# A change to a kernel

A Trainium2 kernel in Tile. Each change is traced through the code before it is run; then its result is given, and at the end why.

## The inputs

From the reference program:

~~~python
D_MODEL = 1024
BATCH = 1
SEQ = 1024
DEPTH = 1
N_META = 16
BLOCK = 128
WINDOW = 128
HEAD_DIM = 64
A_HEADS = D_MODEL // 256
A_V_DIM = 2 * HEAD_DIM
A_WIDTH = A_HEADS * A_V_DIM
B_HEADS = D_MODEL // 128
B_KV_HEADS = max(1, B_HEADS // 4)
B_GROUP = B_HEADS // B_KV_HEADS
B_WIDTH = B_HEADS * HEAD_DIM
D_FF = -(-8 * D_MODEL // (3 * 256)) * 256
EPS = 1e-6
QA_W = A_HEADS * 2 * HEAD_DIM
KA_W = A_HEADS * 2 * HEAD_DIM
VA_W = A_WIDTH
QB_W = B_WIDTH
KB_W = B_KV_HEADS * HEAD_DIM
VB_W = B_KV_HEADS * HEAD_DIM
GATE_W = D_MODEL
PROJ_W = QA_W + KA_W + VA_W + QB_W + KB_W + VB_W + 2 * GATE_W
kernel_name = "hybrid_diffattn_swa_gated_encoder"
_drawn_inputs = setup_inputs
def setup_inputs(seed: int = 0) -> dict:
    key = jax.random.key(seed)
    ks = jax.random.split(key, 20)
    def w(k, shape, fan_in):
        return jax.random.normal(k, shape, jnp.float32) * (fan_in ** -0.5)
    def gain(k, shape):
        return 1.0 + 0.02 * jax.random.normal(k, shape, jnp.float32)
    return {
        "x": jax.random.normal(ks[0], (BATCH, SEQ, D_MODEL), jnp.float32),
        "meta_tokens": jax.random.normal(ks[1], (N_META, D_MODEL), jnp.float32),
        "norm_mix": gain(ks[2], (DEPTH, D_MODEL)),
        "w_in": w(ks[3], (DEPTH, D_MODEL, PROJ_W), D_MODEL),
        "lambda_q1": 0.1 * jax.random.normal(ks[4], (DEPTH, HEAD_DIM), jnp.float32),
        "lambda_k1": 0.1 * jax.random.normal(ks[5], (DEPTH, HEAD_DIM), jnp.float32),
        "lambda_q2": 0.1 * jax.random.normal(ks[6], (DEPTH, HEAD_DIM), jnp.float32),
        "lambda_k2": 0.1 * jax.random.normal(ks[7], (DEPTH, HEAD_DIM), jnp.float32),
        "subln_gain": gain(ks[8], (DEPTH, A_V_DIM)),
        "sink_logits": 0.5 * jax.random.normal(ks[9], (DEPTH, B_HEADS), jnp.float32),
        "w_branch_a": w(ks[10], (DEPTH, A_WIDTH, D_MODEL), A_WIDTH),
        "w_branch_b": w(ks[11], (DEPTH, B_WIDTH, D_MODEL), B_WIDTH),
        "w_out": w(ks[12], (DEPTH, D_MODEL, D_MODEL), D_MODEL),
        "norm_ffn": gain(ks[13], (DEPTH, D_MODEL)),
        "w_ff_gate": w(ks[14], (DEPTH, D_MODEL, D_FF), D_MODEL),
        "w_ff_up": w(ks[15], (DEPTH, D_MODEL, D_FF), D_MODEL),
        "w_ff_down": w(ks[16], (DEPTH, D_FF, D_MODEL), D_FF),
        "norm_final": gain(ks[17], (D_MODEL,)),
    }
def setup_inputs(seed=0):
    import zlib
    import numpy as np
    out = dict(_drawn_inputs(seed))
    spreads = {}
    factors = {'norm_mix': 3.231,
     'lambda_k1': 3.904,
     'lambda_q2': 4.143,
     'subln_gain': 6.242,
     'sink_logits': 64.0,
     'norm_ffn': 3.974,
     'norm_final': 8.264}
    for name, (base, spread) in spreads.items():
        noise = np.random.default_rng([zlib.crc32(name.encode()), seed]).standard_normal(out[name].shape)
        drawn = base * np.exp(spread * noise) if base else spread * noise
        out[name] = __import__('jax').numpy.asarray(drawn.astype(out[name].dtype))
    for name, factor in factors.items():
        out[name] = (out[name] * factor).astype(out[name].dtype)
    return out
~~~

## The kernel

This version passes the check below. Parts that the changes do not touch are left out, as marked.

~~~python
from contextlib import ExitStack
from itertools import chain
import concourse.bass as bass
import concourse.tile as tile
from concourse import mybir
from concourse.masks import make_identity
from concourse._compat import with_exitstack
F32 = mybir.dt.float32
F32R = mybir.dt.float32r
I32 = mybir.dt.int32
AF = mybir.ActivationFunctionType
ALU = mybir.AluOpType
AX = mybir.AxisListType
PSUM = bass.MemoryType.PSUM
DRAM = bass.MemoryType.DRAM
P = 128
S = 1024
D = 1024
NM = 16
L = S + NM
DC = D // P
NT = S // P
HD = 64
AH = 4
BH = 8
BG = 2
FF = 2816
NF = FF // P
EPS = 1e-6
LAMBDA_INIT = 0.2
FAR = 1e32
SC = 5
N_WAIT = 3
PP2 = 2
COMBINE_POOL = (0, 1, 2, 3)
SLOTS = "sgsgsngsgsgstntnt"
S_BUFS = (2, 2)
AT_BUFS = 2
G_BUFS = 2
HOLD = 36
GT_BUFS = 4
WB_BUFS = 3
RAW_BUFS = 2
G_HEAD = 6
G_FIRST = 18
QK_BUFS = 3
W_BUFS = 2
X_BUFS = 2
T_LAG = 1
# ... lines 50 to 56 stand in the diff
def encoder_block(ctx: ExitStack, tc: tile.TileContext, x, meta, norm_mix, w_in, lq1, lk1, lq2, lk2,
                  subln, sink, w_ba, w_bb, w_o, norm_ffn, w_g, w_u, w_d, norm_final, out, dbg=None):
    nc = tc.nc
    x = x[0]
    out = out[0]
    w_in, w_ba, w_bb, w_o = w_in[0], w_ba[0], w_bb[0], w_o[0]
    w_g, w_u, w_d = w_g[0], w_u[0], w_d[0]
    def f32(ap):
        return ap.bitcast(F32)
    def pool(name, side="left", space=None, bufs=1):
        kw = {} if space is None else {"space": space}
        if space is not DRAM:
            kw["reuse_waits"] = "tile"
        cm = tc.tile_pool(name=name, bufs=bufs, side=side, **kw)
        p = cm.__enter__()
        return p, lambda: cm.__exit__(None, None, None)
    const, close_const = pool("const")
    small, close_small = pool("small", bufs=4)
    dram, close_dram = pool("dram", space=DRAM)
    def bank(p, tag, name, bufs):
        return p.tile([P, 512], F32, tag=tag, name=name, bufs=bufs)
    qa_d = [dram.tile([2, P, S], F32, name=f"qa_d{h}") for h in range(AH)]
    ka_d = [dram.tile([2, P, L], F32, name=f"ka_d{h}") for h in range(AH)]
    va_d = [dram.tile([P, 2, 9, P], F32, name=f"va_d{h}") for h in range(AH)]
    g_d = [dram.tile([P, S], F32, name=f"g_d{i}") for i in range(16)]
    ya_d = [dram.tile([P, S], F32, name=f"ya_d{h}") for h in range(4)]
    yb_d = [dram.tile([P, S], F32, name=f"yb_d{h}") for h in range(4)]
    ident = const.tile([P, P], F32, name="ident")
    make_identity(nc, ident)
    ones = const.tile([P, 1], F32, name="ones")
    nc.gpsimd.memset(ones, 1.0)
    neg_half = const.tile([P, 4], F32, name="neg_half")
    nc.gpsimd.memset(neg_half, -0.5)
    def split(hi, lo, src, lo_eng):
        nc.scalar.activation(hi, src, AF.Copy)
        lo_eng.tensor_tensor(lo, src, f32(hi), ALU.subtract)
    def rstd_of(ss, n, parts, name):
        r = small.tile([P, 1], F32, tag="rstd", name=name)
        nc.gpsimd.tensor_scalar(r[:parts], ss, 1.0 / n, EPS, ALU.mult, ALU.add)
        nc.gpsimd.tensor_tensor(r[:parts], r[:parts], neg_half[:parts, 0:1], ALU.pow)
        return r
    def row(p, src, n, name):
        t = p.tile([P, n], F32, name=name, bufs=1)
        nc.sync.dma_start(t, src.broadcast_to([P, n]))
        return t
    def normed(p, src, parts, gain, name, tag="xn", bufs=2, on_pool=False):
        xn = p.tile([P, D], F32, tag=tag, name=f"xn_{name}", bufs=bufs)
        ss = small.tile([P, 1], F32, tag="ss", name=f"ss_{name}")
        nc.scalar.activation(xn[:parts], src, AF.Square, accum_out=ss[:parts])
        r = rstd_of(ss[:parts], D, parts, f"rstd_{name}")
        if on_pool:
            nc.gpsimd.tensor_scalar(xn[:parts], src, r[:parts], 1.0, ALU.mult, ALU.mult)
            nc.gpsimd.tensor_tensor(xn[:parts], xn[:parts], gain[:parts], ALU.mult)
        else:
            nc.vector.scalar_tensor_tensor(xn[:parts], src, r[:parts], gain[:parts], ALU.mult, ALU.mult)
        return xn
    def transposed(pp, xn, parts, hi, lo, at, name):
        for b in range(2):
            pt = pp(f"ptn_{name}_{b}").rearrange("p (c t) -> p c t", c=4)
            for c in range(4):
                k = 4 * b + c
                nc.tensor.transpose(pt[:, c, :parts], xn[:parts, k * P:(k + 1) * P], ident[:parts, :parts])
            h = hi[:, 4 * b:4 * b + 4, at:at + parts]
            nc.scalar.activation(h, pt[:, :, :parts], AF.Copy)
            nc.vector.tensor_tensor(lo[:, 4 * b:4 * b + 4, at:at + parts], pt[:, :, :parts], f32(h), ALU.subtract)
    acon, close_acon = pool("acon", "right")
    hpool, close_hpool = pool("hpool", "right")
    wpool, close_wpool = pool("wpool", "right")
    stage, close_stage = pool("stage", "right")
    psum2 = None
    psum1, close_psum1 = pool("psum1", space=PSUM)
    def pp_bank(name):
        return bank(psum1, "pp", name, 3 if psum1 is not psum2 else PP2)
    hT_hi = hpool.tile([P, DC, L], F32R, name="hT_hi")
    hT_lo = hpool.tile([P, DC, L], F32R, name="hT_lo")
# ... lines 132 to 137 left out
    def prep(col, name, p=None):
        w = wpool.tile([P, DC, P], F32, tag="w", name=f"w_{name}", bufs=2)
        nc.sync.dma_start(w, w_in[:, col:col + P].rearrange("(c p) n -> p c n", p=P))
        p, bufs = (p, 1) if p else (wpool, W_BUFS)
        wh = p.tile([P, DC, P], F32R, tag="wh", name=f"wh_{name}", bufs=bufs)
        wl = p.tile([P, DC, P], F32R, tag="wl", name=f"wl_{name}", bufs=bufs)
        split(wh, wl, w, nc.gpsimd)
        return wh, wl
# ... lines 146 to 152 left out
    def ensure(n):
        while order and len(prepped) < n:
            col = order.pop(0)
            prepped[col] = prep(col, f"c{col}")
    turning_v = []
    def project_steps(col, chunks, name, evac):
        wh, wl = prepped.pop(col)
        terms = [(wh, hT_hi), (wh, hT_lo), (wl, hT_hi)]
        for at, n in chunks:
            ps = pp_bank(f"pp_{name}_{at}")
            for c in range(DC):
                for i, (a, b) in enumerate(terms):
                    nc.tensor.matmul(ps[:, :n], a[:, c, :], b[:, c, at:at + n],
                                     start=(c == 0 and i == 0), stop=(c == DC - 1 and i == 2))
                if c == DC - 1:
                    evac(ps[:, :n], at, n)
                yield
    def project(col, chunks, name, evac):
        ensure(1)
        for i, _ in enumerate(project_steps(col, chunks, name, evac)):
            if i % DC == V_AT and turning_v:
                next(turning_v[0], None)
        ensure(W_BUFS - 1)
    def evac_split(scale, consume):
        def run(ps, at, n):
            st = stage.tile([P, 2, 512], F32R, tag="qk", name="qk_stage", bufs=QK_BUFS)
            hi, lo = st[:, 0, :n], st[:, 1, :n]
            if scale is None:
                nc.scalar.activation(hi, ps, AF.Copy)
                nc.vector.tensor_tensor(lo, ps, f32(hi), ALU.subtract)
            else:
                nc.scalar.activation(hi, ps, AF.Copy, scale=scale)
                nc.vector.scalar_tensor_tensor(lo, ps, scale, f32(hi), ALU.mult, ALU.subtract)
            consume(f32(st), at, n)
        return run
    def project_v(col, name, evac):
        vt = bpool.tile([P, L + NM], F32, tag="vt", name=f"vt_{name}", bufs=1)
        project(col, K_CHUNKS, name, lambda ps, at, n: nc.scalar.copy(vt[:, at:at + n], ps))
        nc.vector.tensor_copy(vt[:, L:L + NM], vt[:, S:L])
        def turn():
            for b in range(3):
                nb = 4 if b < 2 else 1
                kp = P if b < 2 else 2 * NM
                pt = pp_bank(f"pv_{name}_{b}").rearrange("p (c t) -> p c t", c=4)
                for i in range(nb):
                    k = 4 * b + i
                    nc.tensor.transpose(pt[:kp, i, :], vt[:, k * P:k * P + kp], ident)
                evac(pt[:kp, :nb, :], 4 * b, nb, kp)
                yield
        turning_v[:] = [turn()]
    def flush_v():
        for g in turning_v:
            for _ in g:
                pass
    bpool, close_bpool = pool("bpool")
    kb = [bpool.tile([P, 2, NT, 144], F32R, name=f"kb{g}") for g in range(BG)]
    vb = [bpool.tile([P, 9, P], F32R, name=f"vb{g}") for g in range(BG)]
    def kb_consume(st, at, n):
        b0, nb = at // P, n // P
        for g in range(BG):
            rows = slice(64 * g, 64 * g + 64)
            for hl in range(2):
                for var, dst in ((0, slice(64 * hl, 64 * hl + 64)), (1, slice(64 - 64 * hl, 128 - 64 * hl))):
                    nc.sync.dma_start(f32(kb[g])[dst, var, b0:b0 + nb, 0:P],
                                      st[rows, hl, :nb * P].rearrange("p (b k) -> p b k", k=P))
                    if n % P:
                        nc.sync.dma_start(f32(kb[g])[dst, var, :, P:144],
                                          st[rows, hl, nb * P:n].unsqueeze(1).broadcast_to([64, NT, NM]))
    def vb_evac(pt, k0, nb, kp):
        for g in range(BG):
            src = pt[:, :, 64 * g:64 * g + 64]
            hi = vb[g][:kp, k0:k0 + nb, 0:64]
            lo = vb[g][:kp, k0:k0 + nb, 64:128]
            nc.scalar.activation(hi, src, AF.Copy)
            nc.vector.tensor_tensor(lo, src, f32(hi), ALU.subtract)
    def new_qb(g):
        return bpool.tile([P, 4, S], F32R, tag="qb", name=f"qb{g}", bufs=1)
# ... lines 230 to 243 left out
    def attend_b(g, t, qb):
        nm = f"{g}_{t}"
        b0, b1 = max(t - 1, 0), min(t + 2, NT)
# ... lines 247 to 250 left out
        st = bpool.tile([P, 4, 432], F32, tag="bs", name=f"bs_{nm}", bufs=2)
# ... lines 252 to 255 left out
        for r in range(4):
            ps = bank(psum1, "bs", f"bps_{nm}_{r}", 2)
# ... lines 258 to 263 left out
        for r in range(4):
            nc.scalar.activation(st[:, r, :W], st[:, r, :W], AF.Exp, bias=mn[:, r:r + 1], scale=-1.0,
                                 accum_out=dn[:, r:r + 1])
# ... lines 267 to 275 left out
        def finish():
            py = bank(psum1, "by", f"bpy_{nm}", 1)
            blocks = [(k, P, (k - b0) * 144) for k in range(b0, b1)] + [(8, 2 * NM, (t - b0) * 144 + P)]
            for k, kp, o in blocks:
                pt = bank(psum1, "bt", f"bpt_{nm}_{k}", 2).rearrange("p (r t) -> p r t", r=4)
                for r in range(4):
                    nc.tensor.transpose(pt[:kp, r, :], st[:, r, o:o + P] if k < 8 else md[:, r], ident)
                tr = bpool.tile([P, 2, 4, P], F32R, tag="btr", name=f"btr_{nm}_{k}", bufs=4)
                nc.scalar.activation(tr[:kp, 0], pt[:kp], AF.Copy)
                lo = tr[:, 1] if k < 8 else tr[:NM, 0]
                nc.vector.tensor_tensor(lo, pt[:lo.shape[0]], f32(tr[:lo.shape[0], 0]), ALU.subtract)
                for hl in range(2 if k < 8 else 1):
                    nc.tensor.matmul(py, vb[g][:kp, k, :], tr[:kp, hl].rearrange("p r t -> p (r t)"),
                                     start=(k == b0 and hl == 0), stop=(k == 8))
            y1 = bpool.tile([64, 512], F32, tag="by1", name=f"by1_{nm}", bufs=2)
            nc.scalar.copy(y1, py[64:128])
            nc.vector.tensor_tensor(y1, py[0:64], y1, ALU.add)
            for jj in range(2):
                for par in range(2):
                    r = 2 * jj + par
                    nc.sync.dma_start(yb_d[2 * g + jj][64 * par:64 * par + 64, t * P:(t + 1) * P],
                                      y1[:, r * P:(r + 1) * P])
# ... lines 298 to 304 left out
    xts, xns, done, early = {}, {}, [], []
# ... lines 306 to 315 left out
        tag, bufs = ("vt", 1) if i % 3 == 2 else ("bs", 2)
        xns[t] = normed(bpool, xts.pop(t)[:parts], parts, gmix, f"a{t}", tag=tag, bufs=bufs)
# ... lines 318 to 376 left out
    for i in range(2):
        cols = slice(960 * i, 960 * i + 960)
# ... lines 379 to 414 left out
    def project_a(h):
# ... lines 416 to 423 left out
        def va_evac(pt, k0, nb, kp):
            vs = stage.tile([P, 2, 4, P], F32R, tag="qk", name="va_stage", bufs=QK_BUFS)
            hi, lo = vs[:kp, 0, :nb, :], vs[:kp, 1, :nb, :]
# ... lines 427 to 451 left out
    def branch_w(p, o, src, nme):
        w = p.tile([P, 4, P], F32, tag="w", name=f"wbr{nme}_{o}", bufs=2)
        nc.sync.dma_start(w, src[:, o * P:(o + 1) * P].rearrange("(c p) n -> p c n", p=P))
        wh = p.tile([P, 2, 4, P], F32R, tag="wh", name=f"wbh{nme}_{o}", bufs=WB_BUFS)
        split(wh[:, 0], wh[:, 1], w, nc.gpsimd)
        return wh
    def branch_mm(ps, w, src, tk):
        for j in range(4):
            for n, (a, b) in enumerate(((0, 0), (0, 1), (1, 0))):
                nc.tensor.matmul(ps, w[:, a, j, :], src[j][:, b, tk],
                                 start=(j == 0 and n == 0), stop=(j == 3 and n == 2))
    def gate_steps():
        for i in range(16):
            def g_evac(ps, at, n, i=i):
                st = gstage.tile([P, 512], F32, tag="g", name="gate_stage", bufs=G_BUFS)
                nc.scalar.copy(st, ps)
                nc.sync.dma_start(g_d[i][:, at:at + n], st)
            ensure(1)
            col = (C_GB if i < 8 else C_GA) + (i % 8) * P
            for _ in project_steps(col, Q_CHUNKS, f"g{i}", g_evac):
                yield
            ensure(W_BUFS - 1)
    close_stage()
    gstage, close_stage = pool("gstage", "right")
# ... lines 476 to 478 left out
    def load_a(h):
        p = apool
        qs, ks = [None, None], [None, None]
        for m in (1, 0):
            q = qs[m] = p.tile([P, S], F32R, tag=f"q{m}", name=f"aq{h}_{m}")
            k = ks[m] = p.tile([P, 2, L], F32R, tag=f"k{m}", name=f"ak{h}_{m}")
# ... lines 485 to 493 left out
    def scores_a(h, t, ld, s):
        slope = 2.0 ** -(2 * (h + 1))
        qs, ks, _ = ld
        nm = f"{h}_{t}"
        mn = small.tile([P, 2, 4], F32, tag="amn", name=f"amn_{nm}")
        dn = small.tile([P, 2], F32, tag="adn", name=f"adn_{nm}")
        u0 = 896 - t * P
        for m in (1, 0):
            s[m] = apool.tile([P, L + 2 * NM], F32, tag=f"s{m}", name=f"as{m}_{nm}", bufs=S_BUFS[m])
            low = far_a
            for i, (k0, n) in enumerate(A_CHUNKS):
                ps = bank(psum2, "sc", f"aps_{nm}_{m}_{k0}", SC)
                for vv in range(2):
                    nc.tensor.matmul(ps[:, :n], qs[m][:, t * P:(t + 1) * P], ks[m][:, vv, k0:k0 + n],
                                     start=(vv == 0), stop=(vv == 1))
                parts = [(k0, min(k0 + n, S), dist[:, u0 + k0:u0 + min(k0 + n, S)])]
                if k0 + n > S:
                    parts.insert(0, (S, L, no_dist))
                for j, (a, b, far_by) in enumerate(parts):
                    nc.vector.tensor_tensor_reduce(s[m][:, a:b], ps[:, a - k0:b - k0], far_by, slope, low,
                                                   ALU.add, ALU.min, mn[:, m, i + j:i + j + 1])
                    low = mn[:, m, i + j:i + j + 1]
                if i < 2:
                    yield
            nc.scalar.activation(s[m][:, 0:L], s[m][:, 0:L], AF.Exp, bias=low, scale=-1.0, accum_out=dn[:, m:m + 1])
            nc.vector.reciprocal(dn[:, m:m + 1], dn[:, m:m + 1])
            if m:
                (nc.gpsimd if t % 4 in COMBINE_POOL else nc.vector).tensor_scalar(
                    s[1][:, 0:L], s[1][:, 0:L], dn[:, 1:2], neglam, ALU.mult, ALU.mult)
            yield
        nc.vector.scalar_tensor_tensor(s[0][:, 0:L], s[0][:, 0:L], dn[:, 0:1], s[1][:, 0:L], ALU.mult, ALU.add)
        nc.gpsimd.tensor_copy(s[0][:, L:L + 2 * NM].rearrange("p (a k) -> p a k", a=2),
                              s[0][:, S:L].unsqueeze(1).broadcast_to([P, 2, NM]))
    def transpose_a(h, t, s, at_):
        i = t % 2
        for b in range(3):
            nb = 4 if b < 2 else 1
            kp = P if b < 2 else 3 * NM
            pt = bank(psum2, "sc", f"apt_{h}_{t}_{b}", SC).rearrange("p (k t) -> p k t", k=4)
            for j in range(nb):
                k = 4 * b + j
                nc.tensor.transpose(pt[:kp, j, :], s[:, k * P:k * P + kp], ident)
            hi = at_[:kp, 4 * b:4 * b + nb, 0, i * P:(i + 1) * P]
            lo = at_[:, 4 * b:4 * b + nb, 1, i * P:(i + 1) * P] if b < 2 else hi[:NM]
            nc.scalar.activation(hi, pt[:kp, :nb], AF.Copy)
            nc.vector.tensor_tensor(lo, pt[:lo.shape[0], :nb], f32(hi)[:lo.shape[0]], ALU.subtract)
            yield
    def values_a(h, t, v, at_, py):
        cols = slice(t % 4 // 2 * 256, t % 4 // 2 * 256 + 256)
        for part in range(3):
            for k in range(3 * part, 3 * part + 3):
                kp = P if k < 8 else 3 * NM
                for j, (a, b) in enumerate(((0, 0), (0, 1), (1, 0)) if k < 8 else ((0, 0),)):
                    nc.tensor.matmul(py[:, cols], v[:kp, a, k, :], at_[:kp, k, b, :],
                                     start=(k == 0 and j == 0), stop=(k == 8))
            yield
    def normed_a(h, c, py):
        nm = f"{h}_{c}"
        ysq = apool.tile([P, 512], F32, tag="ysq", name=f"ysq_{nm}", bufs=1)
        nc.scalar.activation(ysq, py, AF.Square)
        yg = apool.tile([P, 512], F32, tag="yg", name=f"yg_{nm}", bufs=2)
        nc.scalar.activation(yg, py, AF.Copy, scale=gsub)
        yield
        pst = bank(psum2, "sc", f"apst_{nm}", SC)
        for i in range(4):
            nc.tensor.matmul(pst[:, i:i + 1], ysq[:, i * P:(i + 1) * P], ones, start=True, stop=True)
        f = small.tile([P, 4], F32, tag="af", name=f"af_{nm}", bufs=2)
        nc.vector.tensor_scalar(f, pst[:, 0:4], 1.0 / P, EPS, ALU.mult, ALU.add)
        nc.gpsimd.tensor_tensor(f, f, neg_half, ALU.pow)
        for _ in range(N_WAIT):
            yield
        pf = bank(psum2, "sc", f"apf_{nm}", SC)
        for i in range(4):
            nc.tensor.transpose(pf[:, i * P:(i + 1) * P], f[:, i:i + 1].broadcast_to([P, P]), ident)
        nc.vector.tensor_tensor(yg, yg, pf, ALU.mult)
        nc.sync.dma_start(ya_d[h][:, c * 512:c * 512 + 512], yg)
        yield
    gates = gate_steps()
    n_gates = [256 - HOLD]
    def fill(n):
        while n > 0 and n_gates[0] > 0:
# ... lines 575 to 577 left out
    def turn(done):
        h, t, s, at_, v = done
        yield from transpose_a(h, t, s[0], at_)
    def later(done):
        h, t, s, at_, v = done
        if t % 4 == 1:
            acc[0] = bank(psum2, "acc", f"apy_{h}_{t}", 1)
        yield from values_a(h, t, v, at_, acc[0])
        if t % 4 == 3:
            yield from normed_a(h, t // 4, acc[0])
    order_pe = tc.manual_schedule(engines={mybir.EngineType.PE})
    order_pe.__enter__()
    tiles, turning, tail = [], iter(()), []
    def step_tail():
        while tail and next(tail[0], True):
            tail.pop(0)
    for n in range(AH * NT + T_LAG):
        scoring, turning = iter(()), iter(())
        if n < AH * NT:
            h, t = divmod(n, NT)
# ... lines 598 to 600 left out
            if t % 2 == 0:
                at_ = apool.tile([P, 9, 2, 256], F32R, tag="at", name=f"at{h}_{t}", bufs=AT_BUFS)
            s = [None, None]
            tiles.append((h, t, s, at_, ld[2]))
            scoring = scores_a(h, t, ld, s)
        if n >= T_LAG:
            turning = turn(tiles[n - T_LAG])
        for what in SLOTS:
            if what == "s":
                next(scoring, None)
            elif what == "t":
                next(turning, None)
            elif what == "n":
                step_tail()
            else:
                fill(1)
        for _ in scoring:
            pass
        for _ in turning:
            pass
        if n >= T_LAG and tiles[n - T_LAG][1] % 2:
            tail.append(later(tiles[n - T_LAG]))
    n_gates[0] += HOLD
    while tail:
        step_tail()
        fill(4)
    order_pe.__exit__(None, None, None)
    close_apool()
    fill(1000)
    ypool, close_ypool = pool("ypool")
    close_psum2()
    close_stage()
    close_wpool()
    close_hpool()
    close_acon()
# ... lines 636 to 646 stand in the diff
    def load_y(p, src, nme):
        ys = []
        for j in range(4):
            raw = ypool.tile([P, S], F32, tag="raw", name=f"raw_{nme}{j}", bufs=RAW_BUFS)
            nc.sync.dma_start(raw, src[j])
            ys.append(p.tile([P, 2, S], F32R, name=f"{nme}{j}"))
            split(ys[j][:, 0], ys[j][:, 1], raw, nc.vector)
        return ys
    yb = load_y(ybpool, yb_d, "yb")
    def gated(i, o, half, w, src):
        tk = slice(half * 512, half * 512 + 512)
        gt = ypool.tile([P, 512], F32, tag="gt", name=f"gt_{i}_{o}_{half}", bufs=GT_BUFS)
        nc.sync.dma_start(gt, g_d[8 * i + o][:, tk])
        nc.scalar.activation(gt, gt, AF.Sigmoid)
        ps = ps_bank(f"ppa_{o}_{half}_{i}")
        branch_mm(ps, w, src, tk)
        return gt, ps, tk
    for o in range(DC):
        w = first_w[o] if o < 2 else branch_w(ypool, o, w_bb, "b")
        for half in range(2):
            gt, ps, tk = gated(0, o, half, w, yb)
            nc.vector.tensor_tensor(tb[:, o, tk], gt, ps, ALU.mult)
    close_yb()
    yapool, close_ya = pool("yapool")
    ya = load_y(yapool, ya_d, "ya")
    mpool, close_mpool = pool("mpool", "right")
    mT = mpool.tile([P, DC, 2, S], F32R, name="mT")
    for o in range(DC):
        w = branch_w(ypool, o, w_ba, "a")
        for half in range(2):
            gt, ps, tk = gated(1, o, half, w, ya)
# ... lines 678 to 703 stand in the diff
        cols = slice(q * 256, q * 256 + 256)
# ... lines 705 to 711 stand in the diff
        out_proj(t, 0)
    prep_wo(2)
    for t in range(NT):
        out_proj(t, 1)
# ... lines 716 to 824 stand in the diff
        'w_ff_up', 'w_ff_down', 'norm_final']
_OUTS = [((1, 1024, 1024), 'float32')]
def kernel(**inputs):
    import numpy as _np
    import concourse.bacc as _bacc
# ... lines 830 to 836 stand in the diff
        arrays[f"in_{name}_dram"] = a
        args.append(nc.dram_tensor(f"in_{name}_dram", a.shape, _mybir.dt.from_np(a.dtype), kind="ExternalInput").ap())
    for i, (shape, dtype) in enumerate(_OUTS):
        dt = _mybir.dt.from_np(_np.dtype(dtype))
        args.append(nc.dram_tensor(f"out_{i}_dram", shape, dt, kind="ExternalOutput").ap())
    with _tile.TileContext(nc, **SCHED) as tc:
        encoder_block(tc, *args)
    r = _run(nc, [arrays], core_ids=[0])
    got = tuple(r.results[0][f"out_{i}_dram"] for i in range(len(_OUTS)))
    return got[0]
~~~

## The check

Each version is built for the chip and then run in the instruction-level simulator with its race detector on. The run must end, and the outputs must be finite and agree with the reference within bounds. A version can fail by a data race, a semaphore race, a deadlock, NaN or inf, wrong values, a read of memory that it has not written, or a refusal by the build. The simulator fills memory that was never written with NaN and refuses most reads of bytes that still belong to an earlier tile. Tile gives a tile its slot at its first write; tiles of one tag take their slots in the order in which the code first writes them, while other ready work may be reordered; a deadlock over slots is found when the kernel is built. The race detector takes semaphore waits and drains, with what follows from them, as order. Queue order serves between TensorE's matmuls and transposes, except in the row-tile case below; on another engine it does not order a compute instruction's write after an earlier compute instruction's read, whatever the distance. It also counts as data races, when nothing orders them, two engines on one PSUM bank and 32-partition quadrant, reads included; two matmuls from different row tiles of one tiling mode into one bank and quadrant; and two Pool instructions in which different Q7 cores both read or both write the same 16 partitions, the cores being counted from each operand's start partition. A wait on an engine's compute instruction covers its earlier compute instructions. Most reads of SBUF or PSUM bytes last written under another tensor's name are refused, padding included.

## Change 1, to the kernel above

~~~diff
--- before.py
+++ after.py
@@ -50,7 +50,16 @@
 V_AT = 2
 LAG = 2
 E_STEPS = 1
-GROUP = 2
+OP_BUFS = 8
+RING_RAW = 5
+PAD = 224
+P_BUFS = 5
+S_TMP = 4
+C_BUFS = 8
+AHEAD = 7
+D_AHEAD = 4
+STAGGER = 3
+NJ = NF // 2
 SCHED = dict(schedule_with_timeline_sim=True)
 C_QA, C_KA, C_VA, C_QB, C_KB, C_VB, C_GA, C_GB = 0, 512, 1024, 1536, 2048, 2176, 2304, 3328
 @with_exitstack
@@ -636,11 +645,27 @@
     psum3, close_psum3 = pool("psum3", space=PSUM)
     def ps_bank(name):
         return bank(psum3, "bank", name, 8)
+    pad, close_pad = pool("pad", "right")
+    pad.tile([P, PAD // 4], F32, name="pad")
     ring, close_ring = pool("ring", "right")
-    opool, close_opool = pool("opool", "right")
-    def ring_tile(name):
-        return ring.tile([P, 2, 2, DC, P], F32R, tag="w", name=name, bufs=2)
-    wohs = [ring_tile(f"woh_{q}") for q in range(2)]
+    def op_tile(name):
+        return ring.tile([P, 2, 512], F32R, tag="op", name=name, bufs=OP_BUFS)
+    def raw_tile(name):
+        return ring.tile([P, 1024], F32, tag="raw", name=name, bufs=RING_RAW)
+    wos = {}
+    def prep_wo(q):
+        cols = slice(q * 256, q * 256 + 256)
+        pieces = []
+        for c in range(0, DC, 4):
+            w = raw_tile(f"wo_{q}_{c}").rearrange("p (c n) -> p c n", n=256)
+            nc.sync.dma_start(w, w_o[c * P:(c + 4) * P, cols].rearrange("(c p) n -> p c n", p=P))
+            for i in range(2):
+                wh = op_tile(f"woh_{q}_{c}_{i}").rearrange("p a (c n) -> p a c n", n=256)
+                split(wh[:, 0], wh[:, 1], w[:, 2 * i:2 * i + 2], nc.gpsimd)
+                pieces.append(wh)
+        wos[q] = pieces
+    prep_wo(0)
+    prep_wo(1)
     tb = ypool.tile([P, DC, S], F32, name="tb")
     ybpool, close_yb = pool("ybpool")
     first_w = [branch_w(ypool, o, w_bb, "b") for o in range(2)]
@@ -678,26 +703,20 @@
             nc.vector.tensor_tensor(gt, gt, ps, ALU.mult)
             nc.gpsimd.tensor_tensor(gt, gt, tb[:, o, tk], ALU.add)
             split(mT[:, o, 0, tk], mT[:, o, 1, tk], gt, nc.vector)
-    wos = []
-    def prep_wo(q):
-        cols = slice(q * 256, q * 256 + 256)
-        wh = (wohs[q] if q < 2 else ring_tile(f"woh_{q}")).rearrange("p a b c n -> p a (b c n)").rearrange("p a (c n) -> p a c n", n=256)
-        for c in range(0, DC, 4):
-            w = ring.tile([P, 4, 256], F32, tag="xn", name=f"wo_{q}_{c}", bufs=X_BUFS)
-            nc.sync.dma_start(w, w_o[c * P:(c + 4) * P, cols].rearrange("(c p) n -> p c n", p=P))
-            split(wh[:, 0, c:c + 4], wh[:, 1, c:c + 4], w, nc.gpsimd)
-        wos.append(wh)
-    prep_wo(0)
-    prep_wo(1)
     close_ya()
     close_ypool()
+    opool, close_opool = pool("opool", "right")
+    bops, close_bops = pool("bops")
+    pcopy, close_pcopy = pool("pcopy")
     h2pool, close_h2 = pool("h2pool")
+    def half_op(p, name):
+        return p.tile([P, 2, 4, 512], F32R, name=name)
+    def p_tile(name):
+        return pcopy.tile([P, 512], F32, tag="pc", name=name, bufs=P_BUFS)
+    b11, b21, b22 = (half_op(bops, n) for n in ("b11", "b21", "b22"))
     h2 = h2pool.tile([P, NT, D], F32, name="h2")
     for t in range(NT):
         nc.sync.dma_start(h2[:, t, :], x[t * P:(t + 1) * P, :])
-    hnpool, close_hn = pool("hnpool")
-    hn_hi = hnpool.tile([P, DC, S], F32R, name="hn_hi")
-    hn_lo = hnpool.tile([P, DC, S], F32R, name="hn_lo")
     gffn = row(opool, norm_ffn, D, "gffn")
     def out_proj(t, q):
         ps = ps_bank(f"po_{q}_{t}")
@@ -705,7 +724,7 @@
         tk = slice(t * P, (t + 1) * P)
         for c in range(DC):
             for n, (a, b) in enumerate(((0, 0), (0, 1), (1, 0))):
-                nc.tensor.matmul(ps[:, :256], mT[:, c, a, tk], wos[q][:, b, c, :],
+                nc.tensor.matmul(ps[:, :256], mT[:, c, a, tk], wos[q][c // 2][:, b, c % 2, :],
                                  start=(c == 0 and n == 0), stop=(c == DC - 1 and n == 2))
         nc.vector.tensor_tensor(h2[:, t, cols], h2[:, t, cols], ps[:, :256], ALU.add)
     for t in range(NT):
@@ -716,109 +735,307 @@
     prep_wo(3)
     for t in range(NT):
         out_proj(t, 2)
-    def prep_ff(f):
-        wh = ring_tile(f"wff_{f}")
-        for i, src in enumerate((w_g, w_u)):
-            w = ring.tile([P, DC, P], F32, tag="xn", name=f"wf{i}_{f}", bufs=X_BUFS)
-            nc.sync.dma_start(w, src[:, f * P:(f + 1) * P].rearrange("(c p) n -> p c n", p=P))
-            split(wh[:, i, 0], wh[:, i, 1], w, nc.gpsimd)
-        return wh
-    ahead = prep_ff(0)
-    xns = {}
+    first, rest = (1, 2), (6, 5, 7, 3, 4)
+    raws, temps = {}, {}
+    def load_unit(i, fp, ahead=False):
+        src = (w_g, w_u)[i]
+        if ahead:
+            w = raw_tile(f"wf{i}_{fp}").rearrange("p (c n) -> p c n", n=P)
+            nc.sync.dma_start(w, src[:, fp * 256:fp * 256 + P].rearrange("(c p) n -> p c n", p=P))
+            raws[i, fp, 0], raws[i, fp, 1] = w[:, 0:4], w[:, 4:8]
+            return
+        for kh in range(2):
+            w = raw_tile(f"wf{i}_{fp}_{kh}").rearrange("p (c n) -> p c n", n=256)
+            nc.sync.dma_start(w, src[kh * 512:kh * 512 + 512, fp * 256:fp * 256 + 256].rearrange("(c p) n -> p c n", p=P))
+            raws[i, fp, kh] = w
+    def s_tile(name):
+        return spool.tile([P, 4, P], F32, tag="s", name=name, bufs=S_TMP)
+    def weights(i, fp, p):
+        if p == 1 or (p == 6 and fp == 1):
+            load_unit(i, fp, p == 1 and fp == 1)
+        nm = f"{i}_{fp}_{p}"
+        a11, a12 = (raws[i, fp, kh][:, :, 0:P] for kh in range(2))
+        a21, a22 = (raws[i, fp, kh][:, :, P:256] for kh in range(2)) if p not in first else (None, None)
+        if p == 6:
+            s1, s2 = s_tile(f"s1_{nm}"), s_tile(f"s2_{nm}")
+            nc.vector.tensor_tensor(s1, a21, a22, ALU.add)
+            nc.vector.tensor_tensor(s2, s1, a11, ALU.subtract)
+            temps[i, fp] = s1, s2
+            src = s2
+        elif p == 5:
+            src = temps[i, fp][0]
+        elif p == 7:
+            src = s_tile(f"s3_{nm}")
+            nc.vector.tensor_tensor(src, a11, a21, ALU.subtract)
+        elif p == 3:
+            src = s_tile(f"s4_{nm}")
+            nc.vector.tensor_tensor(src, a12, temps[i, fp][1], ALU.subtract)
+        else:
+            src = {1: a11, 2: a12, 4: a22}[p]
+        op = op_tile(f"wop_{nm}").rearrange("p a (c n) -> p a c n", n=P)
+        split(op[:, 0], op[:, 1], src, nc.gpsimd)
+        return op
+    a_d = {p: [dram.tile([P, 512], F32, name=f"aop_{p}_{j}") for j in range(NJ)] for p in (1, 2, 6, 5, 7, 3, 4)}
+    h2_d = [dram.tile([P, D], F32, name=f"h2_d{t}") for t in range(NT)]
+    order_f = [(0, p, i) for p in first for i in range(2)] + [(1, p, i) for i in range(2) for p in first]
+    order_f += [(fp, p, i) for fp in (0, 1) for p in rest for i in range(2)]
+    order_f += [(fp, p, i) for fp in range(2, NJ) for p in first + rest for i in range(2)]
+    steps = [("f", s) for s in order_f] + [("d", (p, j)) for p in first + (3, 6, 5, 7, 4) for j in range(NJ)]
+    ops, prepared = {}, [0]
+    def prepare(n):
+        while prepared[0] < min(n, len(steps)):
+            kind, s = steps[prepared[0]]
+            ops[kind, s] = weights(s[2], s[0], s[1]) if kind == "f" else down_ops(*s)
+            prepared[0] += 1
+    xns, b12 = {}, {}
     def turn_f(t):
-        transposed(ps_bank, xns.pop(t), P, hn_hi, hn_lo, t * P, f"f{t}")
+        xn = xns.pop(t)
+        cols = slice(t // 2 * P, t // 2 * P + P)
+        for b in range(2):
+            pt = ps_bank(f"ptn_f{t}_{b}").rearrange("p (c t) -> p c t", c=4)
+            for c in range(4):
+                k = 4 * b + c
+                nc.tensor.transpose(pt[:, c, :], xn[:, k * P:(k + 1) * P], ident)
+            if t % 2 and b == 0:
+                b12[t // 2] = p_tile(f"b12_{t}").rearrange("p (c t) -> p c t", c=4)
+                nc.scalar.copy(b12[t // 2], pt)
+            else:
+                op = b22 if t % 2 else (b11, b21)[b]
+                nc.scalar.activation(op[:, 0, :, cols], pt, AF.Copy)
+                nc.vector.tensor_tensor(op[:, 1, :, cols], pt, f32(op[:, 0, :, cols]), ALU.subtract)
     order_pe = tc.manual_schedule(engines={mybir.EngineType.PE})
     order_pe.__enter__()
     for t in range(NT):
         out_proj(t, 3)
         if t >= LAG:
             turn_f(t - LAG)
-        xns[t] = normed(ring, h2[:, t, :], P, gffn, f"f{t}", bufs=X_BUFS)
+        xn = raw_tile(f"xn_f{t}")
+        ss = small.tile([P, 1], F32, tag="ss", name=f"ss_f{t}")
+        nc.scalar.activation(xn, h2[:, t, :], AF.Square, accum_out=ss)
+        r = rstd_of(ss, D, P, f"rstd_f{t}")
+        nc.vector.scalar_tensor_tensor(xn, h2[:, t, :], r, gffn, ALU.mult, ALU.mult)
+        nc.sync.dma_start(h2_d[t], h2[:, t, :])
+        xns[t] = xn
+        if t == NT - 1:
+            prepare(4)
+    turn_f(NT - 2)
+    turn_f(NT - 1)
+    close_opool()
     close_mpool()
-    close_opool()
-    gpool, close_gpool = pool("gpool", "right")
-    def prep_down(f):
-        wd = gpool.tile([P, D], F32, tag="wd", name=f"wd_{f}", bufs=2)
-        nc.sync.dma_start(wd, w_d[f * P:(f + 1) * P, :])
-        wdh = gpool.tile([P, 2, D], F32R, tag="wdh", name=f"wdh_{f}", bufs=GROUP + 1)
-        split(wdh[:, 0], wdh[:, 1], wd, nc.gpsimd)
-        return wdh
-    def gate_up(f, ws, act):
-        for half in range(2):
-            tk = slice(half * 512, half * 512 + 512)
-            pgu = [ps_bank(f"pgu_{f}_{half}_{i}") for i in range(2)]
-            for i in range(2):
-                for c in range(DC):
-                    for n, (a, b) in enumerate(((0, hn_hi), (0, hn_lo), (1, hn_hi))):
-                        nc.tensor.matmul(pgu[i], ws[:, i, a, c, :], b[:, c, tk],
-                                         start=(c == 0 and n == 0), stop=(c == DC - 1 and n == 2))
-                if i == 0:
-                    yield
-            sg = gpool.tile([P, 512], F32, tag="sg", name=f"sg_{f}_{half}", bufs=2)
-            nc.scalar.activation(sg, pgu[0], AF.Silu)
-            nc.vector.tensor_tensor(sg, sg, pgu[1], ALU.mult)
-            split(act[:, 0, tk], act[:, 1, tk], sg, nc.vector)
-            yield
-    def down(g0, acts, wds, t, after=None):
-        tk = slice(t * P, (t + 1) * P)
-        last = len(acts) - 1
-        for half in range(2):
-            cols = slice(half * 512, half * 512 + 512)
-            ps = ps_bank(f"pd_{g0}_{t}_{half}")
-            for i, (act, wdh) in enumerate(zip(acts, wds)):
-                for n, (a, b) in enumerate(((0, 0), (0, 1), (1, 0))):
-                    nc.tensor.matmul(ps, act[:, a, tk], wdh[:, b, cols],
-                                     start=(i == 0 and n == 0), stop=(i == last and n == 2))
-            nc.vector.tensor_tensor(h2[:, t, cols], h2[:, t, cols], ps, ALU.add)
-            if after:
-                after(half, cols)
+    close_h2()
+    topool, close_topool = pool("topool", "right")
+    spool, close_spool = pool("spool")
+    cpool, close_cpool = pool("cpool")
+    def c_tile(name):
+        return cpool.tile([P, 512], F32, tag="c", name=name, bufs=C_BUFS)
+    t_ops = {p: half_op(topool, f"t_{p}") for p in (5, 6, 7, 4)}
+    b_ops = {1: b11, 2: b21, 3: b22, **t_ops}
+    def tokens(p, u, src):
+        cols = slice(u * P, u * P + P)
+        split(t_ops[p][:, 0, :, cols], t_ops[p][:, 1, :, cols], src, nc.gpsimd)
+    def less(out, op, u, sub, flip=False):
+        cols = slice(u * P, u * P + P)
+        hi, lo = f32(op[:, 0, :, cols]), f32(op[:, 1, :, cols])
+        if flip:
+            nc.vector.tensor_tensor(out, sub, hi, ALU.subtract)
+            nc.vector.tensor_tensor(out, out, lo, ALU.subtract)
+        else:
+            nc.vector.tensor_tensor(out, hi, sub, ALU.subtract)
+            nc.vector.tensor_tensor(out, out, lo, ALU.add)
+    def four(t):
+        return t.rearrange("p (c t) -> p c t", c=4)
+    t2s = []
+    for u in range(4):
+        t1, t2 = four(c_tile(f"t1_{u}")), four(c_tile(f"t2_{u}"))
+        less(t1, b11, u, b12[u], flip=True)
+        less(t2, b22, u, t1)
+        tokens(6, u, t2)
+        tokens(5, u, t1)
+        t2s.append(t2)
+    for u in range(4):
+        t3 = four(c_tile(f"t3_{u}"))
+        less(t3, b22, u, b12[u])
+        tokens(7, u, t3)
+    for u in range(4):
+        t4 = four(c_tile(f"t4_{u}"))
+        less(t4, b21, u, t2s[u])
+        tokens(4, u, t4)
+    st = {}
+    def product_f(fp, p, i):
+        op, b = ops.pop(("f", (fp, p, i))), b_ops[p]
+        u = st.setdefault((i, fp), {})
+        nm = f"{i}_{fp}"
+        which = {1: "b1", 6: "b1", 7: "b1", 4: "b1", 2: "b2", 5: "b3", 3: "b3"}[p]
+        if p in (1, 2, 5):
+            u[which] = ps_bank(f"pg_{nm}_{p}")
+        ps = u[which]
+        for c in range(4):
+            for n, (x, y) in enumerate(((0, 0), (0, 1), (1, 0))):
+                nc.tensor.matmul(ps, op[:, x, c, :], b[:, y, c, :], start=(p in (1, 2, 5) and c == 0 and n == 0),
+                                 stop=(p in (4, 2, 3) and c == 3 and n == 2), skip_group_check=True)
+        g = st.setdefault(("c", fp), {})
+        def result(key, src, other=None):
+            if i == 0:
+                c = g[key] = c_tile(f"c_{nm}_{key}")
+                if other is not None:
+                    nc.vector.tensor_tensor(c, src, other, ALU.add)
+                    src = c
+                nc.scalar.activation(c, src, AF.Silu)
+            else:
+                if other is not None:
+                    nc.vector.tensor_tensor(other, src, other, ALU.add)
+                    src = other
+                nc.vector.tensor_tensor(g[key], g[key], src, ALU.mult)
+        if p in (1, 5):
+            u[p] = p_tile(f"p{p}_{nm}")
+            nc.scalar.copy(u[p], ps)
+        elif p == 6:
+            u[p] = p_tile(f"u2_{nm}")
+            nc.scalar.copy(u[p], ps)
+        elif p == 2:
+            result("11", ps, u[1])
+        elif p == 7:
+            result("22", ps, u[5])
+        elif p == 3:
+            result("12", ps, u[6])
+        else:
+            result("21", ps)
+            if i:
+                a11, a21, a12, a22 = g["11"], g["12"], g["21"], g["22"]
+                nc.sync.dma_start(a_d[1][fp], a11)
+                s1, s2, s3, s4 = (c_tile(f"as{k}_{fp}") for k in range(1, 5))
+                nc.gpsimd.tensor_tensor(s1, a21, a22, ALU.add)
+                nc.sync.dma_start(a_d[4][fp], a22)
+                nc.gpsimd.tensor_tensor(s3, a11, a21, ALU.subtract)
+                nc.sync.dma_start(a_d[7][fp], s3)
+                nc.gpsimd.tensor_tensor(s2, s1, a11, ALU.subtract)
+                nc.sync.dma_start(a_d[5][fp], s1)
+                nc.sync.dma_start(a_d[6][fp], s2)
+                nc.gpsimd.tensor_tensor(s4, a12, s2, ALU.subtract)
+                nc.sync.dma_start(a_d[2][fp], a12)
+                nc.sync.dma_start(a_d[3][fp], s4)
+    wt = {}
+    def down_ops(p, j):
+        nm = f"{p}_{j}"
+        ra = raw_tile(f"ra_{nm}")
+        nc.sync.dma_start(ra[:, 0:512], a_d[p][j])
+        if p in (1, 2, 3):
+            rb = raw_tile(f"rb_{nm}")
+            if p == 3:
+                for k in range(2):
+                    nc.sync.dma_start(rb[:, 512 * k:512 * k + 512], w_d[(2 * j + k) * P:(2 * j + k + 1) * P, 512:])
+                src = rb[:, 512:]
+                late.append(lambda: nc.vector.tensor_tensor(wt[7][:, j], rb[:, 512:], rb[:, 0:512], ALU.subtract))
+            else:
+                nc.sync.dma_start(rb, w_d[(2 * j + p - 1) * P:(2 * j + p) * P, :])
+                src = rb[:, 0:512]
+                if p == 1:
+                    late.append(lambda: nc.vector.tensor_tensor(wt[5][:, j], rb[:, 512:], rb[:, 0:512], ALU.subtract))
+                else:
+                    def both():
+                        nc.vector.tensor_tensor(wt[6][:, j], rb[:, 512:], wt[5][:, j], ALU.subtract)
+                        nc.vector.tensor_tensor(wt[4][:, j], rb[:, 0:512], wt[6][:, j], ALU.subtract)
+                    late.append(both)
+        else:
+            src = wt[p][:, j]
+        oa, ob = op_tile(f"oa_{nm}"), op_tile(f"ob_{nm}")
+        split(oa[:, 0], oa[:, 1], ra[:, 0:512], nc.gpsimd)
+        split(ob[:, 0], ob[:, 1], src, nc.vector)
+        return oa, ob
+    late = []
+    nf = len(order_f)
+    for n in range(nf):
+        prepare(n + AHEAD if n + AHEAD < nf else nf + (n + AHEAD - nf) // 2)
+        product_f(*steps[n][1])
+    close_cpool()
+    close_spool()
+    close_topool()
+    close_pcopy()
+    close_bops()
+    ypool, close_y = pool("ypool2")
+    y = ypool.tile([P, NT, D], F32, name="y")
+    for t in range(NT):
+        nc.sync.dma_start(y[:, t, :], h2_d[t])
+    wtpool, close_wt = pool("wtpool")
+    for p in (5, 6, 7, 4):
+        wt[p] = wtpool.tile([P, NJ, 512], F32, name=f"wt_{p}")
+    upool, close_u = pool("upool")
+    us = [upool.tile([P, 512], F32, name=f"u_{u}") for u in range(4)]
+    nfin = row(upool, norm_final.rearrange("(o n) -> o n", o=1), D, "nfin")
+    sums, outs = {}, {}
+    def add(t, half, src, eng=None):
+        cols = slice(half * 512, half * 512 + 512)
+        (eng or nc.vector).tensor_tensor(y[:, t, cols], y[:, t, cols], src, ALU.add)
+    def square(t, half):
+        cols = slice(half * 512, half * 512 + 512)
+        if t not in sums:
+            sums[t] = small.tile([P, 2], F32, tag="ss2", name=f"ss_o{t}")
+            outs[t] = upool.tile([P, D], F32, tag="o", name=f"o_{t}", bufs=4)
+        nc.scalar.activation(outs[t][:, cols], y[:, t, cols], AF.Square, accum_out=sums[t][:, half:half + 1])
     def finish(t):
-        p, tag, bufs = (gpool, "wd", 2) if t % 2 else (ring, "xn", X_BUFS)
-        o = p.tile([P, D], F32, tag=tag, name=f"o_{t}", bufs=bufs)
-        ss = small.tile([P, 2], F32, tag="ss2", name=f"ss_o{t}")
-        def square(half, cols):
-            nc.scalar.activation(o[:, cols], h2[:, t, cols], AF.Square, accum_out=ss[:, half:half + 1])
-        down(g0, acts, wds, t, square)
+        ss, o = sums[t], outs[t]
         r = small.tile([P, 1], F32, tag="rstd", name=f"rstd_o{t}")
         nc.vector.tensor_tensor(r, ss[:, 0:1], ss[:, 1:2], ALU.add)
         nc.vector.tensor_scalar(r, r, 1.0 / D, EPS, ALU.mult, ALU.add)
         nc.gpsimd.tensor_tensor(r, r, neg_half[:, 0:1], ALU.pow)
-        if t < NT - 1:
-            if t in (0, 2, 4):
-                nc.scalar.activation(o, h2[:, t, :], AF.Copy, scale=r)
-                nc.gpsimd.tensor_tensor(o, o, nfin, ALU.mult)
-            else:
-                nc.vector.scalar_tensor_tensor(o, h2[:, t, :], r, nfin, ALU.mult, ALU.mult)
-            nc.sync.dma_start(out[t * P:(t + 1) * P, :], o)
+        for i in range(2):
+            cols = slice(i * 512, i * 512 + 512)
+            nc.vector.scalar_tensor_tensor(o[:, cols], y[:, t, cols], r, nfin[:, cols], ALU.mult, ALU.mult)
+            nc.sync.dma_start(out[t * P:(t + 1) * P, cols], o[:, cols])
+    def evict(p, u, ps):
+        even, odd = 2 * u, 2 * u + 1
+        if p == 1:
+            nc.scalar.copy(us[u], ps)
+            add(even, 0, ps)
+        elif p == 2:
+            add(even, 0, ps)
+            square(even, 0)
+        elif p == 3:
+            add(even, 1, ps)
+        elif p == 6:
+            nc.vector.tensor_tensor(us[u], us[u], ps, ALU.add)
+            add(even, 1, us[u], nc.gpsimd)
+            add(odd, 0, us[u], nc.gpsimd)
+            add(odd, 1, us[u], nc.gpsimd)
+        elif p == 5:
+            add(even, 1, ps)
+            add(odd, 1, ps)
+            square(even, 1)
+            finish(even)
+        elif p == 7:
+            add(odd, 1, ps)
+            add(odd, 0, ps)
+            square(odd, 1)
         else:
-            for i in range(2):
-                cols = slice(i * 512, i * 512 + 512)
-                nc.vector.scalar_tensor_tensor(o[:, cols], h2[:, t, cols], r, nfin[:, cols], ALU.mult, ALU.mult)
-                nc.sync.dma_start(out[t * P:(t + 1) * P, cols], o[:, cols])
-    acts, wds, g0 = [], [], 0
-    late = list(range(NT - LAG, NT))
-    for f in range(NF):
-        ws, ahead = ahead, None
-        wds.append(prep_down(f))
-        acts.append(gpool.tile([P, 2, S], F32R, tag="act", name=f"act_{f}", bufs=GROUP + 1))
-        for _ in gate_up(f, ws, acts[-1]):
-            if late:
-                turn_f(late.pop(0))
-        if f == 0:
-            order_pe.__exit__(None, None, None)
-        if f + 1 < NF:
-            ahead = prep_ff(f + 1)
-        if len(acts) < GROUP and f + 1 < NF:
-            continue
-        if f + 1 == NF:
-            nfin = row(gpool, norm_final.rearrange("(o n) -> o n", o=1), D, "nfin")
-        for t in range(NT):
-            if f + 1 < NF:
-                down(g0, acts, wds, t)
-            else:
-                finish(t)
-        acts, wds, g0 = [], [], f + 1
-    for close in (close_gpool, close_ring, close_hn, close_h2, close_psum3, close_dram, close_small, close_const):
+            add(odd, 0, ps)
+            square(odd, 0)
+            finish(odd)
+    def product_d(p, j, us_, ps):
+        oa, ob = ops["d", (p, j)]
+        for u in us_:
+            for n, (a, b) in enumerate(((0, 0), (0, 1), (1, 0))):
+                nc.tensor.matmul(ps[u], oa[:, a, u * P:(u + 1) * P], ob[:, b, :],
+                                 start=(j == 0 and n == 0), stop=(j == NJ - 1 and n == 2))
+    for n in range(nf, len(steps)):
+        p, j = steps[n][1]
+        if j == 0:
+            ps = [ps_bank(f"pd_{p}_{u}") for u in range(4)]
+        prepare(n + D_AHEAD)
+        while late:
+            late.pop(0)()
+        if p == 4 and j >= NJ - STAGGER:
+            if j == NJ - 1:
+                for u in range(4):
+                    for k in range(NJ - STAGGER, NJ):
+                        product_d(p, k, [u], ps)
+                    evict(p, u, ps[u])
+        else:
+            product_d(p, j, range(4), ps)
+            if j == NJ - 1:
+                for u in range(4):
+                    evict(p, u, ps[u])
+    order_pe.__exit__(None, None, None)
+    for close in (close_u, close_wt, close_y, close_ring, close_pad, close_psum3, close_dram, close_small, close_const):
         close()
 _INS = ['x', 'meta_tokens', 'norm_mix', 'w_in', 'lambda_q1', 'lambda_k1', 'lambda_q2', 'lambda_k2',
         'subln_gain', 'sink_logits', 'w_branch_a', 'w_branch_b', 'w_out', 'norm_ffn', 'w_ff_gate',
@@ -830,7 +1047,7 @@
     import concourse.tile as _tile
     from concourse import mybir as _mybir
     from concourse.bass_utils import run_bass_kernel_spmd as _run
-    nc = _bacc.Bacc("TRN2", target_bir_lowering=False, num_devices=1)
+    nc = _bacc.Bacc("TRN2", target_bir_lowering=False, num_devices=1, dynamic_dma_scratch_size=1024)
     arrays, args = {}, []
     for name in _INS:
         a = _np.ascontiguousarray(inputs[name])
~~~

### Trace

1. Inventory of the diff.
   - Constants: `GROUP` goes; `OP_BUFS=8`, `RING_RAW=5`, `PAD=224`, `P_BUFS=5`, `S_TMP=4`, `C_BUFS=8`, `AHEAD=7`, `D_AHEAD=4`, `STAGGER=3`, `NJ=11` come.
   - Ring: tags `op` (8 x 4 KiB) and `raw` (5 x 4 KiB), plus a `pad` pool. `prep_wo` moves up; `wos[q]` becomes four pieces.
   - `hn` tiles go; `b11`, `b21`, `b22`, `pc` tiles come. `out_proj` indexes `wos[q][c // 2][:, b, c % 2, :]`.
   - Gate/up becomes seven half products per 256 columns. Activations go through DRAM `a_d`, the residual through `h2_d`. Down becomes seven products into `y`.
   - PE manual order now runs to the end; `dynamic_dma_scratch_size=1024`.

2. `wos` layout. A piece is `p a (c n)` with c=2, n=256. Pieces come in the order (c=0,i=0), (0,1), (4,0), (4,1), holding c 0-1, 2-3, 4-5, 6-7. c=5 reads piece 2, index 1, which `w[:, 2 * i:2 * i + 2]` filled with row block 5. Right. Two calls take 8 op slots; call 2 takes those of q=0, whose readers precede it in code.

3. Space, ring with mpool and the y pools: ring 32768+20480=53248, pad 224, mT 65536, ypool 8192+4096+12288+8192+32768=65536, yapool 32768. Sum 217312. With 1 KiB of scratch, 229376-1024=228352 remain, so 11040 are left for const (about 600) and small tiles of tens of bytes. With the old 16 KiB scratch it would not fit, so the scratch line matters. Every printed DMA is on `nc.sync`, and the Trainium skill's DMA page ties the SBUF descriptor rings to GpSimd-issued DMAs only; the small scratch starves nothing visible. Later: ring+pad+mT+gffn 4096+bops 49152+pcopy 10240+h2 32768=215264, fits. F phase about 198 KiB; down phase y 32, wt 88, upool 28, ring 52: about 200 KiB.

4. Pool nesting. Right: pad, ring, mpool, opool; closed opool then mpool. Left: bops, pcopy, h2; h2 closed, then spool, cpool; closed cpool, spool, topool (right), pcopy, bops. Both sides are last-in first-out.

5. Do `raw` slots deadlock around `prepare(4)`? At t=7 the live tiles are xn_f6 and xn_f7, then four weight loads: six against five. The sixth waits for xn_f6, released by `turn_f(NT - 2)`. In the fixed PE order that follows `turn_f(5)` and needs no weight product; its evacuations are on ACT and DVE, which are not under the manual order. The wait is met.

6. `raw` in the F phase. fp=0 holds four; the fp=1 `ahead` load holds a fifth, both products of i=0 using it before i=1 loads, as order_f has `[(1, p, i) for i in range(2) for p in first]`. At (1,6,0) two loads need fp 0's i=0 tiles, last read by p=4 weights emitted before. For fp=1 p=6, `load_unit` reloads with full 256 columns, so a21/a22 exist.

7. Raw at the turn into down. At n=nf-1, `prepare(nf + 3)`: three `rb` tiles live until their `late` readers, which are emitted only in the down loop; `ra` tiles free after their splits. At n=nf, prepare brings ra3, rb3: 3+2=5 slots. Exactly fits, since slots come from a free pool. Then `late.pop(0)()` drains. wt tiles wait only for F-phase memory, whose products need no further raw. No cycle.

8. `op` slots: n=0 holds 7; n=nf-1 holds 1+6=7; n=nf-3 holds 3+4=7; down holds 4x2=8. With p=4, j=8 the list ends, leaving 6 for the staggered ones. Fits.

9. `s` tag: s1,s2 for each i=4; s3 takes s1's slot after p=5's split; s4 takes s3's. `pc`: b12 holds four, p1 of i=0 the fifth, the next waits on t3, which needs no PE. Rest: u2 and p5 for both i=4. `c`: t1,t2=8, then t3 over t1, t4 over t3. In fp=0: 4 keys, fp 1's "11", s1, s3, s2=8; s4 needs a freed slot, and a22's readers s1 and the DMA precede. Met.

10. PSUM. `b1` of fp 0 and 1: four banks, two `b3`, transient `b2`: at most 8. Only p 1, 2, 5 start; p 6, 7, 4 add on b1. The copy of ps between p=1 and p=6 reads an open group; the PSUM page allows a synchronised read there, and Tile orders same-bank pairs. `start` clears only its own bank. Down uses four banks per p, two sets in eight.

11. Algebra, gate/up. S1=A21+A22, S2=S1-A11, S3=A11-A21, S4=A12-S2; T1=B12-B11 via `flip=True`, T2=B22-T1, T3=B22-B12, and t4=B21-T2, negated, so its product is added. b1: P1, then P1+P6 copied to u2, then +P7 with u5 gives C22, then +P4 gives C21. b3: P5 copied, +P3+u2 gives C12. C11=P1+P2. All match. Token columns: odd t writes b12 (b=0) or b22, even t b11 and b21; column u is tile 2u or 2u+1.

12. Activation blocks: `a11, a21, a12, a22 = g["11"], g["12"], g["21"], g["22"]` transposes properly. Down weights: wt5=B12-B11, wt6=B22-wt5, wt4=B21-wt6, wt7=B22-B12 (rb halves are B12, B22). Closure variables are parameters of `down_ops`, so j is fixed. First read of wt6 by `down_ops`: step (6,0), prepared at (3,7), after all p=2 `late` calls.

13. Evictions: even/0 gets P1+P2; even/1 P3+U2+P5; odd/0 U2+P7+P4; odd/1 U2+P5+P7. Squares come after each half's last add. `o` and `ss2` have 4 slots: four even tiles from p=2, freed by finish at p=5, then odd at p=7. Stagger: u runs j=8,9,10 with stop at 10, start done at j=0.

14. Operands. Each vector op has at most one PSUM input; Pool touches SBUF only (`us[u]`, y, c tiles among others) from partition 0. Matmuls are full 128 rows, N=512.

15. Precision: the sums are formed in fp32 and split again into hi and lo; Winograd growth is a small factor. No large loss follows.

16. Forecast. No fault was found. The riskiest access is the five-slot `raw` ring at the turn into down, closed by `ra` being freed at its split and `late` draining right after `prepare`. What remains open is the never-written `pad` tile and `skip_group_check`, on which the Trainium skill does not say. A pass is expected.

Verdict before the run: it passes the check (chance of passing: 83 in 100).

### Result

The version passed the check.

## Why change 1 passed

A near version deadlocked:

~~~text
DeadlockException: Deadlock detected!
Tile wf0_1_1_8870 (needed by I-8871, InstDMACopy from kernel.py::743) is waiting for a slot of tag 'raw' of pool 'ring' (bufs=5); all of that tag's slots are held by wf0_0_0_8724, wf0_0_1_8726, wf0_1_0_8868, wf1_0_0_8731, wf1_0_1_8733.
Tile s3_0_0_7_8999 (needed by I-9000, InstTensorTensor from kernel.py::763) is waiting for a slot of tag 's' of pool 'spool' (bufs=4); all of that tag's slots are held by s1_0_0_6_8918, s1_1_0_6_8941, s2_0_0_6_8919, s2_1_0_6_8942.
If the tiles on a line above must be live at the same time, raise bufs= for their tag or give some of them another tag.
  line 1054, in kernel: with _tile.TileContext(nc, **SCHED) as tc:
~~~

From that version to this one:

~~~diff
--- before.py
+++ after.py
@@ -736,7 +736,13 @@
     for t in range(NT):
         out_proj(t, 2)
+    first, rest = (1, 2), (6, 5, 7, 3, 4)
     raws, temps = {}, {}
-    def load_unit(i, fp):
+    def load_unit(i, fp, ahead=False):
         src = (w_g, w_u)[i]
+        if ahead:
+            w = raw_tile(f"wf{i}_{fp}").rearrange("p (c n) -> p c n", n=P)
+            nc.sync.dma_start(w, src[:, fp * 256:fp * 256 + P].rearrange("(c p) n -> p c n", p=P))
+            raws[i, fp, 0], raws[i, fp, 1] = w[:, 0:4], w[:, 4:8]
+            return
         for kh in range(2):
             w = raw_tile(f"wf{i}_{fp}_{kh}").rearrange("p (c n) -> p c n", n=256)
@@ -746,9 +752,9 @@
         return spool.tile([P, 4, P], F32, tag="s", name=name, bufs=S_TMP)
     def weights(i, fp, p):
-        if p == 1:
-            load_unit(i, fp)
+        if p == 1 or (p == 6 and fp == 1):
+            load_unit(i, fp, p == 1 and fp == 1)
         nm = f"{i}_{fp}_{p}"
-        a11, a21 = raws[i, fp, 0][:, :, 0:P], raws[i, fp, 0][:, :, P:256]
-        a12, a22 = raws[i, fp, 1][:, :, 0:P], raws[i, fp, 1][:, :, P:256]
+        a11, a12 = (raws[i, fp, kh][:, :, 0:P] for kh in range(2))
+        a21, a22 = (raws[i, fp, kh][:, :, P:256] for kh in range(2)) if p not in first else (None, None)
         if p == 6:
             s1, s2 = s_tile(f"s1_{nm}"), s_tile(f"s2_{nm}")
@@ -772,6 +778,5 @@
     a_d = {p: [dram.tile([P, 512], F32, name=f"aop_{p}_{j}") for j in range(NJ)] for p in (1, 2, 6, 5, 7, 3, 4)}
     h2_d = [dram.tile([P, D], F32, name=f"h2_d{t}") for t in range(NT)]
-    first, rest = (1, 2), (6, 5, 7, 3, 4)
-    order_f = [(fp, p, i) for fp in (0, 1) for p in first for i in range(2)]
+    order_f = [(0, p, i) for p in first for i in range(2)] + [(1, p, i) for i in range(2) for p in first]
     order_f += [(fp, p, i) for fp in (0, 1) for p in rest for i in range(2)]
     order_f += [(fp, p, i) for fp in range(2, NJ) for p in first + rest for i in range(2)]
~~~

The tightest place is tag `raw`, with `RING_RAW = 5`, while the weights of fp 0 and 1 overlap. Fp 0 loads four tiles, and its `rest` operands still read them. They are prepared only after fp 1's p=1 and p=2, so none of the four can be freed earlier.

The near version loaded two tiles for fp 1, i=0 at that point: six live tiles against five slots. Its message shows this. `wf0_1_1` waits while `wf0_0_0`, `wf0_0_1`, `wf1_0_0`, `wf1_0_1` and `wf0_1_0` hold every slot. The second line, `s3_0_0_7` waiting on the `s1`/`s2` tiles, is likely a consequence: the p=5 splits that free `s1` write later `op` tiles, and these stand behind fp 1's operand in tag order.

This version passes because `if ahead:` loads one tile holding only columns `fp * 256:fp * 256 + P`, split into `w[:, 0:4]` and `w[:, 4:8]`. That is all p=1 and p=2 read, so 4 + 1 = 5. `[(1, p, i) for i in range(2) for p in first]` finishes with i=0's tile before i=1's takes the slot. `(p == 6 and fp == 1)` reloads all 256 columns after fp 0's p=4 operands are made. The rule comes from the message and the stated tag order: once all slots of a tag are held, a tile gets one only when an earlier tile of its tag is released.

The trace in hindsight. The forecast was right. Step 6 decided it: it counts four tiles plus the `ahead` tile, notes the i-major order and finds the reload at p=6. At least three details are false. Step 14, "Matmuls are full 128 rows, N=512": the matmuls of `out_proj` write `ps[:, :256]`, so their N is 256, which is harmless. Step 6, "two loads need fp 0's i=0 tiles": fp 1's `ahead` slot is free by then, so one load can take it and only the other needs an fp 0 slot. Step 12, "prepared at (3,7)": `prepare(n + D_AHEAD)` reaches (6,0) at (3,8), still after every p=2 `late` call. Step 16 ranked the turn into down as riskiest, while the near run broke at step 6's place. The pass settles the doubts over `pad` and `skip_group_check` for the build and simulator only; a chip was not run.

To carry over. When weight loads are prepared ahead of the last readers of the previous block, count the live tiles of the tag at each first write in code order, and check that whatever frees a slot does not itself depend on the waiting tile or stand behind it in tag order or in a fixed engine order.
